# A change to a kernel

A Trainium2 kernel in raw Bass. Each change is traced through the code before it is run; then its result is given, and at the end why.

## The inputs

From the reference program:

~~~python
D_MODEL = 2048
BATCH = 1
SEQ = 256
DEPTH = 2
GRID_W = 64
CTX_LEN = 256
ROPE_THETA = 10000.0
Q_BLOCK = 128
LN_EPS = 1e-6
RMS_EPS = 1e-6
A_HEADS = 8
A_Q_LORA = 768
A_KV_LORA = 512
A_NOPE = 128
A_ROPE = 64
A_V = 128
A_SCALE = (A_NOPE + A_ROPE) ** -0.5
B_HEADS = 8
B_KV_HEADS = 2
B_GROUP = B_HEADS // B_KV_HEADS
B_HEAD_DIM = 128
B_SCALE = B_HEAD_DIM ** -0.5
A_WIDTH = A_HEADS * A_V
B_WIDTH = B_HEADS * B_HEAD_DIM
ATTN_WIDTH = A_WIDTH + B_WIDTH
ATTN_IN = A_Q_LORA + A_KV_LORA + A_ROPE + B_WIDTH + 2 * B_KV_HEADS * B_HEAD_DIM + ATTN_WIDTH
C_EXPAND = 2
C_WIDTH = C_EXPAND * D_MODEL
C_GROUPS = 16
C_GROUP_DIM = C_WIDTH // C_GROUPS
N_EVEN = (DEPTH + 1) // 2
N_ODD = DEPTH // 2
DEEPNORM_ALPHA = (2.0 * DEPTH) ** 0.25
DEEPNORM_BETA = (8.0 * DEPTH) ** -0.25
DEPTH_2 = 1
CHUNK = 64
D_MIX = D_MODEL
D_CONV = D_MIX // 2
D_SSM = D_MIX - D_CONV
CONV_WIDTH = 31
SSM_GROUP = 16
SSM_GROUPS = D_SSM // SSM_GROUP
SSM_STATE = 64
N_MEM = 256
MEM_HEADS = 4
EPS = 1e-6
def setup_inputs(seed=0):
    out = dict(first_inputs(seed))
    for name, value in second_inputs(seed + 1).items():
        if name != "x":
            out[name + "_2"] = value
    return out
def setup_inputs(seed=0):
    import zlib
    import numpy as np
    out = dict(_drawn_inputs(seed))
    spreads = {}
    factors = {'ctx': 7.685,
     'c_ctx': 4.068,
     'ada_b': 8.0,
     'ln_b': 3.04,
     'wq_b': 7.668,
     'q_lora_norm': 8.0,
     'kv_lora_norm': 8.0,
     'wkv_b': 3.464,
     'q_norm_b': 8.0,
     'k_norm_b': 8.0,
     'conv_ln_b_2': 4.048,
     'ssm_lam_re_2': 64.0,
     'norm_mem_g_2': 8.0,
     'mem_norm_g_2': 6.256,
     'norm_ffn_g_2': 8.0,
     'peer_w_q_2': 2.935,
     'peer_keys_2': 2.911,
     'peer_u_2': 3.246,
     'peer_v_2': 2.948}
    for name, (base, spread) in spreads.items():
        noise = np.random.default_rng([zlib.crc32(name.encode()), seed]).standard_normal(out[name].shape)
        drawn = base * np.exp(spread * noise) if base else spread * noise
        out[name] = __import__('jax').numpy.asarray(drawn.astype(out[name].dtype))
    for name, factor in factors.items():
        out[name] = (out[name] * factor).astype(out[name].dtype)
    return out
~~~

## The kernel

This version passes the check below. Parts that the changes do not touch are left out, as marked.

~~~python
from contextlib import ExitStack
import numpy as np
import concourse.bass as bass
from concourse import mybir
F32 = mybir.dt.float32
F32R = mybir.dt.float32r
U32 = mybir.dt.uint32
ACT = mybir.ActivationFunctionType
ALU = mybir.AluOpType
AX_X = mybir.AxisListType.X
P = 128
D = 2048
KD = D // P
SEQ = 256
NT = SEQ // P
EPS = 1e-6
ALPHA = (2.0 * 2) ** 0.25
Q_LORA, KV_LORA, ROPE_A, HEADS, HD = 768, 512, 64, 8, 128
KV_HEADS = 2
A_SCALE = (HD + ROPE_A) ** -0.5
B_SCALE = HD ** -0.5
# ... lines 22 to 26 left out
PAD = TAPS - 1
# ... lines 28 to 34 left out
HH = 2
# ... lines 36 to 52 left out
class Signal:
    def __init__(self, c, name, by=1):
        self.c, self.sem, self.by, self.value = c, c.ctx.enter_context(c.nc.semaphore(name)), by, 0
    def after(self, *names):
        self.value += self.by
        for name in names:
            assert name not in self.c.moments, name
            self.c.moments[name] = (self.sem, self.value)
        return self.sem
# ... lines 62 to 64 left out
        self.side, self.rate, self.owed = [], 1, 0.0
    def wait_ge(self, *moments):
        for m in moments:
            if m is None:
                continue
            if isinstance(m, Signal):
                sem, value = m.sem, m.value
            else:
                while m not in self.c.moments:
                    self.c.stuck[self.name] = m
                    yield None
                sem, value = self.c.moments[m]
            if self.passed.get(sem.name, 0) < value:
                self.eng.wait_ge(sem, value)
                self.passed[sem.name] = value
    def aside(self, n=None):
        if n is None:
            self.owed += self.rate
            n = int(self.owed)
            self.owed -= n
            if not n:
                return
        left = n or -1
        while self.side and left:
            for step in self.side[0]:
                if step:
                    left -= 1
                    break
                yield None
            else:
                self.side.pop(0)
# ... lines 96 to 99 left out
    def __init__(self, name, W, n0, n1, kc=8, starts=None, every=None, width=512, tiles=NT, rate=None, per=1, by_load=None):
        self.name, self.W, self.n0, self.n1, self.kc = name, W, n0, n1, kc
        self.tiles, self.rate, self.by_load = tiles, rate, by_load
        self.K = W.shape[0] // P
        self.blocks = [(n, min(width, n1 - n)) for n in starts or range(n0, n1, width)]
        self.chunks = list(range(0, self.K, kc))
# ... lines 106 to 114 left out
class Core:
    def __init__(self, nc, ctx, I, out):
        self.nc, self.ctx, self.I, self.out = nc, ctx, I, out
        self.moments, self.stuck = {}, {}
# ... lines 119 to 126 left out
        self.arena = self.sb("arena", [P, ARENA])
# ... lines 128 to 132 left out
        self.unit_kept, self.units, self.unit_next, self.unit_of = None, 2 * RING, 0, {}
# ... lines 134 to 136 left out
        self.lin = Banks([self.ps(f"lin{i}") for i in range(4)])
        self.aux_all = self.ctx.enter_context(nc.psum_tensor("aux", [P, 4 * 512], F32))
        self.aux = Banks([self.aux_all[:, i * 512:(i + 1) * 512] for i in range(4)])
        self.bank = {}
        self.ring_in = [Signal(self, f"ring_in{i}", 16) for i in range(2 * RING)]
        self.pe_full = Signal(self, "pe_bank_full")
        self.pe_used = Signal(self, "pe_weights_used")
        self.v_out = Signal(self, "dve_evicted")
# ... lines 145 to 147 left out
        self.a_out = Signal(self, "act_evicted")
# ... lines 149 to 151 left out
        self.ident = self.sb("ident", [P, P])
# ... lines 153 to 180 left out
        self.conv_rows = nc.dram_tensor("conv_rows", (D_CONV, SEQ + STEPS * STACK), F32, kind="Internal").ap()
        self.phases = nc.dram_tensor("phases", (S_TILES // S_BATCH, P, 2 * S_BATCH * SEQ), F32, kind="Internal").ap()
    def sb(self, name, shape, dt=F32):
# ... lines 184 to 205 left out
    def slot(self, load, *shape):
        n = 1
        for s in shape:
            n *= s
        ap = self.flat[:, self.unit_of[load] * UNIT:self.unit_of[load] * UNIT + n]
        return ap.rearrange("p (a b) -> p a b", a=shape[0]) if len(shape) == 2 else ap
    def col(self, name, j=None):
        a, w = COLS[name]
        return self.colpack[:, a:a + w] if j is None else self.colpack[:, a + j:a + j + 1]
# ... lines 215 to 227 left out
def sp_slot(c, load, units=2, at=None):
# ... lines 229 to 239 left out
    c.unit_of[load] = i
# ... lines 241 to 250 left out
        for ch in L.chunks:
# ... lines 252 to 259 left out
def pe_bank(c, banks, key):
    i = banks.next
    banks.next = (i + 1) % len(banks.banks)
    if banks.holder[i] is not None:
        yield from c.pe.wait_ge(("free", banks.holder[i]))
    banks.holder[i] = key
    c.bank[key] = banks.banks[i]
    return banks.banks[i]
# ... lines 268 to 273 left out
        for ch in L.chunks:
# ... lines 275 to 282 left out
                names += [("used", load)] if t == tiles[-1] else []
# ... lines 284 to 286 left out
def pe_cols(c, L, rhs, ready=lambda ch: ()):
# ... lines 288 to 292 left out
        for ch in L.chunks:
# ... lines 294 to 326 left out
def v_copy_out(c, key, dst, src):
    yield from c.v.wait_ge(("full", key))
    c.nc.vector.tensor_copy(dst, src()).then_inc(c.v_out.after(("free", key)), 1)
def a_copy_out(c, key, dst, src):
    yield from c.a.wait_ge(("full", key))
    c.nc.scalar.copy(dst, src()).then_inc(c.a_out.after(("free", key)), 1)
def rows_free(L, tiles, n0=None):
    return [("free", (L.name, n, t)) for n, _ in L.blocks for t in tiles]
# ... lines 335 to 341 left out
    load = (L.name, n, k - k % L.kc)
# ... lines 343 to 353 left out
    load = (L.name, n, k - k % L.kc)
# ... lines 355 to 370 left out
def pe_split_rows(c, L, x_names, lhs, x_turn=None, at={}, sums=1):
# ... lines 372 to 396 left out
                names += [("used", ("parts", L.name))] if t == L.tiles - 1 and i == L.last else []
# ... lines 398 to 403 left out
def pe_split_cols(c, L, x_name, rhs, x_turn=None, before=None, at={}):
# ... lines 405 to 440 left out
def pe_wide_cols(c, L, x_name, both, x_turn=None, at={}, hi_at=0):
# ... lines 442 to 473 left out
def a_first_halves(c, L, dst, ready=lambda b: (), func=None):
    def out(b):
        n, w = L.blocks[b]
        cols = [(j, dst((n - L.n0) // P + j)) for j in range(w // P)]
# ... lines 478 to 491 left out
            c.nc.vector.tensor_tensor(x, x, c.bank[key][:, SEQ:2 * SEQ], ALU.add).then_inc(c.v_out.after(("free", key)), 1)
    return out
class Job:
    def __init__(self, L, out, x_part=None, side=(), end=None, at={}):
        self.L, self.out, self.x_part, self.side, self.end, self.at = L, out, x_part, side, end, at
# ... lines 497 to 499 left out
    blocks = [(job, i) for job in jobs for i in range(job.L.last + 1)]
# ... lines 501 to 506 left out
        L = job.L
# ... lines 508 to 533 left out
    for load in c.parts_after:
# ... lines 535 to 541 left out
    for key, ks in turn_banks(name, nk, nt):
        yield from c.pe.wait_ge(*(ready(ks[0]) if callable(ready) else ready))
        bank = yield from pe_bank(c, c.aux, key)
# ... lines 545 to 551 left out
def turned(c, key, a, nt, f=P):
    return c.bank[key][0:f, a * nt * P:(a + 1) * nt * P]
def v_turn_out(c, name, dst, nk, nt, gain=None, shift=None, f=P):
    for b, (key, ks) in enumerate(turn_banks(name, nk, nt)):
# ... lines 556 to 567 left out
def a_turn_out(c, name, dst, nk, nt, gain=None, shift=None, f=P):
    for b, (key, ks) in enumerate(turn_banks(name, nk, nt)):
# ... lines 570 to 572 left out
        for a, k in enumerate(ks):
# ... lines 574 to 578 left out
            else:
                ins = c.nc.scalar.activation(dst(k), src, ACT.Identity, bias=shift(k), scale=gain(k))
        ins.then_inc(c.a_out.after(("free", key)), 1)
def turn_free(name, nk, nt):
    return [("free", key) for key, _ in turn_banks(name, nk, nt)]
def v_rstd(c, name, dst, src, mul, tmp, free=()):
# ... lines 585 to 603 left out
def v_row_moments(c, name):
    yield from c.v.wait_ge(c.v_step)
    for t in range(NT):
        ins = c.nc.vector.bn_aggr(c.mv[:, t, :], c.bn[:, t, :, :].rearrange("p a b -> p (a b)"))
# ... lines 608 to 610 left out
def v_layer_norm(c, name, src, dst):
    for t in range(NT):
        for j in range(4):
            ins = c.nc.vector.bn_stats(c.bn[:, t, j, :], src(t)[:, j * 512:(j + 1) * 512])
# ... lines 615 to 622 left out
def a_layer_norm(c, name, src, dst):
    yield from a_rstd(c, name, st_tmp(c, NT))
    yield from c.a.wait_ge(("bias", name))
    for n in range(0, D, 512):
        s = slice(n, n + 512)
        c.nc.scalar.activation(dst(1)[:, s], src(1)[:, s], ACT.Identity, bias=c.st[:, 40:41],
                               scale=c.st[:, 1:2]).then_inc(c.a_step.after(("normed", name, 1, n)), 1)
# ... lines 630 to 651 left out
def a_rms_rows(c, name, src, dst):
    yield from c.a.wait_ge(("rstd", name))
    for n in range(0, D, 512):
        s = slice(n, n + 512)
        c.nc.scalar.activation(dst(1)[:, s], src(1)[:, s], ACT.Identity,
                               scale=c.st[:, 1:2]).then_inc(c.a_step.after(("normed", name, 1, n)), 1)
def v_spread(c, name, col, dst, ready):
    for b in range(4):
        yield from c.v.wait_ge(*(ready if b == 0 else [("full", ("spread", name, b - 1))]))
        for j in range(4):
            ins = c.nc.vector.tensor_scalar(c.diag[:, j, :], c.ident[:, :], col[:, b * 4 + j:b * 4 + j + 1], None, ALU.mult)
        ins.then_inc(c.v_step.after(("diag", name, b)), 1)
        yield True
        key = ("spread", name, b)
        yield from c.v.wait_ge(("full", key))
        c.nc.vector.tensor_copy(dst[:, b * 512:(b + 1) * 512], c.bank[key][:, :]).then_inc(c.v_out.after(("free", key)), 1)
# ... lines 668 to 671 left out
        key = ("spread", name, b)
        bank = yield from pe_bank(c, c.aux, key)
# ... lines 674 to 714 left out
def v_modulated(c, layer, n):
    key, j = ("mod", layer, n), n // P
    yield from c.v.wait_ge(("full", key))
    m = c.mod[:, layer, j:j + 4, 0]
    scale = D <= n < 2 * D
# ... lines 720 to 728 left out
        key = ("mod", layer, n)
        bank = yield from pe_bank(c, c.aux, key)
# ... lines 731 to 747 left out
    act(t1, th, ACT.Sin, scale=0.5).then_inc(step.after(("ph", "sin")), 1)
def v_phases(c):
# ... lines 750 to 773 left out
    for out, x0, x1, op in ((t1, t1, t1, ALU.mult), (cs, t1, None, None), (t0, c.rho[:, :], cs, ALU.mult),
# ... lines 775 to 779 left out
        if out is cs:
            ins = vs(cs, x0, -2.0, 1.0, ALU.mult, ALU.add)
        elif op is None:
            ins = c.nc.vector.reciprocal(out, x0)
        elif isinstance(x1, float):
            ins = vs(out, x0, x1, None, op)
        else:
            ins = vt(out, x0, x1, op)
# ... lines 788 to 838 left out
MOD_WIDTH = 1024
# ... lines 840 to 845 left out
        self.L = Lin("mem_v_gap%d" % i, c.I["w_kv_mem_2"][0], n, n + GAP_WIDTH, kc=4, width=GAP_WIDTH)
# ... lines 847 to 861 left out
        key = (G.L.name, n, t)
# ... lines 863 to 871 left out
class MemoryInputs:
    def __init__(self, c):
        self.rows = c.ring[:, 0, :].rearrange("p (t d) -> p t d", t=NT)
        self.keys = c.at(16 * K1, KEY_STAGES * 2, SEQ)
        self.T, self.T_flat = c.at(24 * K1, KD, SEQ), c.at(24 * K1, KD * SEQ)
        parts = c.at_r(20 * K1, 2 * KD * SEQ)
        self.mem_both = parts.rearrange("p (a x) -> p a x", a=2)
        self.parts = [parts[:, 0:KD * SEQ], parts[:, KD * SEQ:]]
# ... lines 880 to 890 left out
def beside_memory():
    mods = [[("mod", b, i) for i in range(MOD_LOADS)] for b in range(MOD_BLOCKS)]
    beside = [[("norm", 0, i) for i in range(6)],
# ... lines 894 to 917 left out
    nc, pe, X = c.nc, c.pe, c.mem_in
# ... lines 919 to 947 left out
def v_mod_weights(c):
    nc, X = c.nc, c.mem_in
# ... lines 950 to 953 left out
    for w in range(2):
        ins = nc.vector.tensor_copy(X.cv[:, :, w], c.cv[:, w, :])
    ins.then_inc(c.v_mod.after("cv"), 1)
def v_beside(c):
    nc, v, X = c.nc, c.v, c.mem_in
    copied, added = mod_due(1), mod_due(3)
    for n, s in enumerate(beside_memory()):
# ... lines 961 to 973 left out
        if s[0] == "part" and s[1:4:2] == (0, 0):
# ... lines 975 to 977 left out
            for k in (4 * q + j for j in ks):
                x = c.attn.xT[0][:, k * SEQ:(k + 1) * SEQ]
                ins = nc.vector.tensor_scalar(x, x, c.mod[:, 0, 16 + k, 0:1], c.mod[:, 0, k, 0:1], ALU.mult, ALU.add)
            ins.then_inc(c.v_out.after(("shifted", q, 1)), 1)
        if s[0] == "part" and s[1:4:2] == (1, 0):
# ... lines 983 to 985 left out
            for j, k in enumerate(ks):
                k += 4 * q
                ins = nc.vector.tensor_scalar(c.attn.xT[w][:, k * SEQ:(k + 1) * SEQ], turned(c, key, j, NT),
# ... lines 989 to 993 left out
def v_modulated_both(c, b):
    key, j, n = ("mod0_cols", b), b * MOD_WIDTH // P, MOD_WIDTH // P
    yield from c.v.wait_ge(("full", key))
    m, scale = c.mod[:, 0, j:j + n, :], b * MOD_WIDTH >= D
# ... lines 998 to 1004 left out
    name, X = INPUTS[w], c.mem_in
# ... lines 1006 to 1014 left out
    name, X = INPUTS[w], c.mem_in
# ... lines 1016 to 1024 left out
def a_beside(c):
    nc, a, X = c.nc, c.a, c.mem_in
    for s in beside_memory():
# ... lines 1028 to 1039 left out
        if s[0] == "part":
            _, w, q, i = s
            name, xT = INPUTS[w], c.attn.xT[w]
            if w == 0 and i == 0:
                key, ks = turn_banks((name, q), 4, NT)[0]
                yield from a.wait_ge(("free", key), *[("modulated", b) for b in range(2 * D // MOD_WIDTH)])
                for k in (4 * q + j for j in ks):
                    x = xT[:, k * SEQ:(k + 1) * SEQ]
                    ins = nc.scalar.activation(x, x, ACT.Identity, bias=c.mod[:, 0, k, w:w + 1], scale=c.mod[:, 0, 16 + k, w:w + 1])
# ... lines 1049 to 1052 left out
            elif w and i == 0:
                key, ks = turn_banks((name, q), 4, NT)[i]
                yield from a.wait_ge(("full", key), *[("modulated", b) for b in range(2 * D // MOD_WIDTH)])
                for j, k in enumerate(ks):
                    k += 4 * q
                    ins = nc.scalar.activation(xT[:, k * SEQ:(k + 1) * SEQ], turned(c, key, j, NT), ACT.Identity,
# ... lines 1059 to 1069 left out
    sp.side = [sp_beside(c)]
# ... lines 1071 to 1080 left out
    pe, X = c.pe, c.mem_in
# ... lines 1082 to 1086 left out
    pe.side, pe.owed = [pe_beside(c)], 0.0
# ... lines 1088 to 1092 left out
    v, X = c.v, c.mem_in
# ... lines 1094 to 1101 left out
    v.side, v.owed = [v_beside(c)], 0.0
# ... lines 1103 to 1108 left out
def a_mem(c):
    a, nc, X = c.a, c.nc, c.mem_in
# ... lines 1111 to 1120 left out
    for q in range(4):
        key, ks = banks[2 * q + 1]
        yield from a.wait_ge(("full", key))
        for i, k in enumerate(ks):
            ins = nc.scalar.activation(X.T[:, k, :], turned(c, key, i, NT), ACT.Identity, scale=c.col("memn_g", k))
# ... lines 1126 to 1131 left out
    a.side, a.owed = [a_beside(c)], 0.0
# ... lines 1133 to 1159 left out
    yield from a_jobs(c, [Job(LK, keys_step, x_part, end=lambda: store_keys(len(LK.blocks) - 1)), Job(LV, out)])
# ... lines 1161 to 1179 left out
        self.parts = [[x_parts[:, 0:KD * SEQ], x_parts[:, KD * SEQ:]], [c.at_r((8 + 4 * a) * K1, KD * SEQ) for a in range(2)]]
# ... lines 1181 to 1199 left out
        self.qT = c.at(13 * K1, HEADS, SEQ)
# ... lines 1201 to 1228 left out
SLOT_STEPS, HEAD_STEPS = 5, 3
# ... lines 1230 to 1232 left out
    sp, X = c.sp, c.attn
    sp.owed = 0.0
    for L in X.lins:
# ... lines 1236 to 1249 left out
    nc, pe, X = c.nc, c.pe, c.attn
# ... lines 1251 to 1295 left out
        key = ("ka", 2 * g + h)
        bank = yield from pe_bank(c, c.lin, key)
# ... lines 1298 to 1303 left out
        key = ("va", g, t)
        bank = yield from pe_bank(c, c.lin, key)
# ... lines 1306 to 1314 left out
        key = ("scores", h, t)
        bank = yield from pe_bank(c, c.lin, key)
# ... lines 1317 to 1326 left out
        key = ("probT", h, t)
        bank = yield from pe_bank(c, c.aux, key)
# ... lines 1329 to 1334 left out
    key = ("mix", h)
    bank = yield from pe_bank(c, c.aux, key)
# ... lines 1337 to 1342 left out
        mm = c.nc.tensor.matmul(bank[:, 0:SEQ], v, X.probT(n)[:, k, :], start=(k == 0), stop=(k == 3))
# ... lines 1344 to 1349 left out
    S = sin.unsqueeze(1).broadcast_to([P, heads, half])
# ... lines 1351 to 1365 left out
    nc, v, X, step = c.nc, c.v, c.attn, c.v_step
# ... lines 1367 to 1386 left out
    nc, v, X, step = c.nc, c.v, c.attn, c.v_step
# ... lines 1388 to 1520 left out
def v_scores(c, X, n):
    h = head(n)
    scale = A_SCALE if h < HEADS else B_SCALE
# ... lines 1524 to 1565 left out
def a_attention(c):
    nc, a, X, step = c.nc, c.a, c.attn, c.a_step
    loaded = Signal(c, "qk_norm_in", 16)
# ... lines 1569 to 1626 left out
def a_exp(c, X, n):
    h = head(n)
    scale = A_SCALE if h < HEADS else B_SCALE
# ... lines 1630 to 1783 left out
def a_part_turn(c, name, x, hi, gain=None, shift=None):
    def part(q):
# ... lines 1786 to 1788 left out
        yield from c.a.wait_ge(*turn_free((name, q), 4, NT))
        a_high_of_x(c, name, q, x, hi)
    return part
def pe_transform(c, X):
    yield from c.pe.wait_ge(("dft", "in"))
    for b in range(KD // 2):
# ... lines 1795 to 1801 left out
        mm.then_inc(c.pe_full.after(("full", key)), 1)
        yield True
    yield from idle(TRANSFORM_STEPS - KD // 2)
def v_transform(c, X):
# ... lines 1806 to 1808 left out
    for b in range(KD // 2):
        q, key = b // 2, ("f_F", b)
        F = X.F[:, q % 2, :]
        yield from v.wait_ge(("full", key))
        for a in range(2):
            o = (b % 2 * 2 + a) * SEQ
            ins = nc.vector.tensor_scalar(F[:, o:o + SEQ], c.bank[key][:, a * SEQ:(a + 1) * SEQ],
                                          c.mod[:, 1, 16 + 2 * b + a, 0:1], None, ALU.mult)
        ins.then_inc(c.v_out.after(("free", key)), 1)
# ... lines 1818 to 1841 left out
def pe_channels(c, X, b):
    nc = c.nc
    for g in (2 * b, 2 * b + 1):
# ... lines 1845 to 1856 left out
        mm.then_inc(c.pe_full.after(("full", key)), 1)
# ... lines 1858 to 1861 left out
def v_channels(c, X, g):
# ... lines 1863 to 1869 left out
    nc.vector.tensor_tensor(y[:, :, 0:SIDE + 2:SIDE + 1], y[:, :, 0:SIDE + 2:SIDE + 1], even[:, :, 0:SIDE + 2:SIDE + 1],
                            ALU.mult).then_inc(c.v_out.after(("free", key)), 1)
# ... lines 1872 to 1910 left out
def a_cols_act(c, L, dst, func):
    def out(b):
        n, w = L.blocks[b]
        for j in range(0, w // P, 2):
            key = (L.name, n, j)
            yield from c.a.wait_ge(("full", key))
            c.nc.scalar.activation(dst((n - L.n0) // P + j), pairs(c.bank[key][:, :]), func).then_inc(
                c.a_out.after(("free", key)), 1)
    return out
def v_fourier(c):
# ... lines 1921 to 1926 left out
    def spread():
        yield from v.wait_ge(("used", ("parts", X.u_lin.name)))
# ... lines 1929 to 1940 left out
def a_fourier(c):
    nc, a, X = c.nc, c.a, c.fourier
    loaded = Signal(c, "dft_in", 16)
    nc.scalar.dma_start(X.dft, c.I["dft"].rearrange("(t p) n -> p t n", p=P)).then_inc(loaded.after(("dft", "in")), 16)
# ... lines 1945 to 1965 left out
class Mixer:
# ... lines 1967 to 2012 left out
    def cols(self, a, k):
        if a == 0:
            return self.hi[:, k * SEQ:(k + 1) * SEQ]
        return self.lo[k // 8][:, k % 8 * SEQ:(k % 8 + 1) * SEQ]
# ... lines 2017 to 2043 left out
def sp_stack(c, X, j0):
    place, first, n = ROW_GROUPS[j0]
    loaded = Signal(c, f"conv_rows{j0}", 16)
# ... lines 2047 to 2054 left out
def sp_mixer(c):
# ... lines 2056 to 2072 left out
    yield from c.sp.wait_ge(("used", last_load(L)))
# ... lines 2074 to 2083 left out
def pe_sums_in_turn(c, key, x, ready):
    bank = yield from pe_bank(c, c.aux, key)
    for j in range(NC):
        yield from c.pe.wait_ge(*ready(j))
        mm = c.nc.tensor.matmul(bank[:, 0:SEQ], c.mean[:, :], x[:, j, :], start=(j == 0), stop=(j == NC - 1))
        if j == NC - 1:
            mm.then_inc(c.pe_full.after(("full", key)), 1)
        yield True
def pe_state_inputs(c, X, k, j0):
# ... lines 2093 to 2103 left out
    mm.then_inc(c.pe_full.after(("full", ("bu", k, j0)), *names), 1)
def pe_states_out(c, X, k):
# ... lines 2106 to 2114 left out
    mm.then_inc(c.pe_full.after(("full", key), *names), 1)
# ... lines 2116 to 2134 left out
def pe_conv(c, X, j):
# ... lines 2136 to 2139 left out
    for g in range(STEPS):
        chunk = 2 * j + g // 4
        yield from pe.wait_ge(("tap", chunk))
        for i in range(4):
            mm = c.nc.tensor.matmul(bank[32 * i:32 * i + 32, 0:SEQ], X.taps[chunk][:, i, g % 4, :],
                                    rows[:, i, STACK * g:STACK * g + SEQ], start=(g == 0), stop=(g == STEPS - 1),
                                    skip_group_check=True)
        if g == STEPS - 1:
            mm.then_inc(c.pe_full.after(("full", ("conv", j)), ("used", ("conv_rows", j))), 1)
        if g % 4 == 3:
            yield from pe.aside(1)
def g_taps(c, X, chunk):
    cols = tap_columns(c, chunk)
    for i in range(4):
        ins = c.nc.gpsimd.tensor_tensor(X.taps[chunk][:, i, :, :], c.ident32[:, :].unsqueeze(1).broadcast_to([P, 4, 32]),
                                        cols[:, i, :].unsqueeze(2).broadcast_to([P, 4, 32]), ALU.mult)
    ins.then_inc(c.g_step.after(("tap", chunk)), 1)
    yield None
def a_taps(c, X, chunk):
    late = chunk + LATE_CHUNKS - len(X.taps)
    yield from c.a.wait_ge(("free", ("ys", 2 * late + 1)) if late >= 0 else ("used", ("parts", X.u_lin.name)))
    cols = tap_columns(c, chunk)
    for i in range(4):
        for g in range(4):
            ins = c.nc.scalar.activation(X.taps[chunk][:, i, g, :], c.ident32[:, :], ACT.Copy, scale=cols[:, i, g:g + 1])
    ins.then_inc(c.a_step.after(("tap", chunk)), 1)
# ... lines 2166 to 2204 left out
def pe_row_sums(c, name, x):
# ... lines 2206 to 2212 left out
    mm.then_inc(c.pe_full.after(("full", key)), 1)
# ... lines 2214 to 2299 left out
def v_mixer(c):
# ... lines 2301 to 2315 left out
    def conv_out(b):
# ... lines 2317 to 2320 left out
        else:
            for i in range(2):
                j = 2 * (b - 1) + 2 * i
                yield from v.wait_ge(("free", (L.name, n, 2 * i)), ("free", (L.name, L.blocks[b - 1][0], 2 * i)))
                cols = X.cpad[:, j:j + 2, PAD:PAD + SEQ]
                vt(cols, cols, pairs(X.sg[:, i, :]), ALU.mult).then_inc(step.after(("cpad", j // 2)), 1)
# ... lines 2327 to 2380 left out
def a_mixer(c):
    nc, a, X, step = c.nc, c.a, c.mixer, c.a_step
    U, L = X.u_lin, X.c_lin
    loaded = Signal(c, "s5_c_in", 16)
    a.side, a.owed = [], 0.0
    yield from a.wait_ge(("H", "post", 1))
    nc.scalar.activation(c.mean[:, :], c.ones[:, :], ACT.Copy, scale=1.0 / D_CONV).then_inc(step.after("mean"), 1)
    nc.scalar.dma_start(X.C.rearrange("p a b h -> p (a b h)"), c.I["s5_c"]).then_inc(loaded.after(("s5_c", "in")), 16)
# ... lines 2389 to 2396 left out
    def cols_out(b):
# ... lines 2398 to 2402 left out
        else:
            for i in range(2):
                key = (L.name, n, 2 * i)
                yield from a.wait_ge(("full", key), ("cpad", i) if b == 3 else None)
                nc.scalar.activation(X.sg[:, i, :], c.bank[key][:, :], ACT.Sigmoid).then_inc(c.a_out.after(("free", key)), 1)
    yield from a_jobs(c, [Job(U, states_out, x_part, at={1: lambda b: nothing() if b else a_gap_values_out(c, c.fourier.G)})])
    def conv_out(j):
        key = ("conv", j)
        yield from a.wait_ge(("full", key))
        nc.scalar.activation(X.convT[:, j, :], c.bank[key][:, 0:SEQ], ACT.Identity, bias=c.col("conv_b", j)).then_inc(
# ... lines 2413 to 2433 left out
    def conv_silu(half):
        for k in range(4 * half, 4 * half + 4):
            yield from a.wait_ge(("conv_normed", k // 2))
            nc.scalar.activation(X.convT[:, k, :], X.cen[:, k, :], ACT.Silu, bias=c.col("conv_ln_b", k),
                                 scale=c.col("conv_ln_g", k)).then_inc(
                step.after(*([("conv_silu", half)] if k % 4 == 3 else [])), 1)
    def high(q):
        g = GROUP_NORMS[q // 2][1]
        yield from a.wait_ge(("conv_silu", q) if q < 2 else ("gated", q - 2))
        for k in range(4 * q, 4 * q + 4):
            s = slice(k * SEQ, (k + 1) * SEQ)
            nc.scalar.activation(X.y_hi[:, s], X.y[:, s], ACT.Copy, scale=c.col(g, k % NC)).then_inc(
# ... lines 2446 to 2519 left out
def pe_ffn_rows(c):
    H, L = c.memory.H, c.memory.L
    return pe_part_turn(c, "ffn_x", lambda t: H[:, t, :], lambda k: added(L, k // 4))
def v_ffn_rows(c, q):
    X = c.experts
    return v_turn_out(c, ("ffn_x", q), lambda k: X.cols(4 * q + k), 4, NT, gain=lambda k: c.col("ffn_g", 4 * q + k))
def a_ffn_rows(c, q):
    X = c.experts
    return a_turn_out(c, ("ffn_x", q), lambda k: X.cols(4 * q + k), 4, NT, gain=lambda k: c.col("ffn_g", 4 * q + k))
def v_ffn_gained(c, q):
    X, L = c.experts, c.memory.L
    n, w = L.blocks[q]
    yield from c.v.wait_ge(("ffn_g", "in"), *added(L, q))
    for t in range(NT):
        c.nc.vector.tensor_tensor(X.hn[:, t, n:n + w], X.H[:, t, n:n + w], X.g_row[:, n:n + w], ALU.mult).then_inc(
            c.v_step.after(("ffn_gained", q, t)), 1)
# ... lines 2536 to 2541 left out
def a_mem_rows(c):
    X = c.memory
    return a_part_turn(c, "mem_x", X.x, X.hr[0], gain=lambda k: c.col("mem_g", k))
# ... lines 2545 to 2552 left out
def sp_memory(c):
    L = c.memory.L
    yield from sp_weights(c, c.memory.q_lin)
    loaded = Signal(c, "ffn_g_in", 16)
    for i, (n, w, ch) in enumerate((n, w, ch) for n, w in L.blocks for ch in L.chunks):
        yield from sp_load(c, (L.name, n, ch), L.src(n, w, ch), L.kc, w, units=L.units)
        if i == 3:
# ... lines 2560 to 2565 stand in the diff
    yield from g.wait_ge(*MEM_STORED, ("memv", "gap", 0), ("memv", "gap", 1), ("low", "mem_x", 3))
    c.nc.gpsimd.dma_start(X.KT, c.memk).then_inc(keys.after(("keys", "back")), 16)
    c.nc.gpsimd.dma_start(X.VV, c.memv).then_inc(values.after(("values", "back")), 16)
def pe_memory(c):
    nc, pe, X, KH = c.nc, c.pe, c.memory, c.memory.KH
    turn = only(3, 2, pe_mem_rows(c))
    def scores(h):
        yield from pe.wait_ge(("keys", "back"), ("free", (X.q_lin.name, X.q_lin.blocks[2 * h + 1][0], 1)))
        key = ("mem_scores", h)
        bank = yield from pe_bank(c, c.aux, key)
        for t in range(NT):
            for k in range(KH):
                mm = nc.tensor.matmul(bank[:, t * SEQ:(t + 1) * SEQ], X.qT[:, h * KH + k, t * P:(t + 1) * P],
                                      X.KT[:, h * KH + k, :], start=(k == 0), stop=(k == KH - 1))
        mm.then_inc(c.pe_full.after(("full", key)), 1)
    def turn_probs(h):
        key = ("mem_probT", h)
        bank = yield from pe_bank(c, c.aux, key)
# ... lines 2584 to 2588 left out
        mm.then_inc(c.pe_full.after(("full", key)), 1)
    def mix(h):
        yield from pe.wait_ge(("free", ("mem_probT", h)), ("values", "back"))
        for j in range(0, KH, 2):
# ... lines 2593 to 2599 left out
            mm.then_inc(c.pe_full.after(("full", key)), 1)
# ... lines 2601 to 2604 left out
def v_memory(c):
# ... lines 2606 to 2614 left out
    def largest(h):
# ... lines 2616 to 2620 left out
        for t in range(NT):
            yield from v.wait_ge(("mem_max", h, t), ("mem_x", "scale"))
# ... lines 2623 to 2652 left out
def a_memory(c):
# ... lines 2654 to 2656 left out
    def exponentials(h):
        key = ("mem_scores", h)
        for t in range(NT):
            yield from a.wait_ge(("mem_bias", h, t))
            names = [("mem_exp", h, t)] + ([("free", key)] if t == NT - 1 else [])
            nc.scalar.activation(X.prob[:, h % 2, t, :], c.bank[key][:, t * SEQ:(t + 1) * SEQ], ACT.Exp,
                                 bias=tmp(h, t)[:, 1:2], scale=X.scale[:, t:t + 1], accum_out=tmp(h, t)[:, 2:3]).then_inc(
                c.a_out.after(*names), 1)
    def mixed_out(h):
        key = ("mem_out", h, 0)
        yield from a.wait_ge(("full", key))
        nc.scalar.copy(X.oT[:, h * KH:h * KH + 2, :], pairs(c.bank[key][:, :])).then_inc(c.a_out.after(("free", key)), 1)
# ... lines 2669 to 2682 left out
class Experts:
    def __init__(self, c):
# ... lines 2685 to 2716 left out
        self.gate_skip = small[:, 14, 0:HH * TOPK]
# ... lines 2718 to 2724 left out
        self.buf_of = {}
        self.tables = (c.I["peer_u_2"][0], c.I["peer_v_2"][0])
        self.sums, self.added, self.diag_holder = {}, None, {}
    def diag_of(self, t, k):
        return sum(1 for j in range(k) if on_pe(t, j)) % 4
# ... lines 2730 to 2736 stand in the diff
WEIGHTS_BEHIND = 4
NO_ROW = 4 * E_KEYS * E_KEYS
def gather_order():
    scored = [(t, 0, k) for t in range(NT) for k in range(E_SLOTS)]
    added = [(t, 1, k) for t in range(NT) for k in range(E_SLOTS)]
    order = scored[:LAG]
    for n in range(len(added)):
        order.append(added[n])
# ... lines 2745 to 2756 left out
    return (done[0], done[2] // TOPK) if done in last else None
def choice_at(t, k):
    n = t * GROUPS + k // (HH * TOPK) + 1
    i = k % (HH * TOPK)
    if n == NT * GROUPS or i % 2 or i // 2 > 9:
# ... lines 2762 to 2767 stand in the diff
    return x.rearrange("p (h k) -> p h k", h=E_HEADS)
def sp_experts(c):
    sp, X = c.sp, c.experts
    for L in X.q_lins:
        yield from sp_weights(c, L)
    loaded, stored = Signal(c, "final_g_in", 16), Signal(c, "out_stored", 16)
    yield from sp.wait_ge(("used", last_load(X.q_lins[-1])))
    c.nc.sync.dma_start(X.f_row, c.I["final_norm_g_2"].partition_broadcast(P)).then_inc(loaded.after(("final_g", "in")), 16)
    for t in range(NT):
        for half in range(2):
            s = slice(half * D // 2, (half + 1) * D // 2)
            yield from sp.wait_ge(("out", t, half))
            c.nc.sync.dma_start(c.out[0, t * P:(t + 1) * P, s], X.H[:, t, s]).then_inc(
# ... lines 2781 to 2787 stand in the diff
        r = slice(sd * E_HALF, (sd + 1) * E_HALF)
        for h in range(n):
# ... lines 2790 to 2802 stand in the diff
            b = (h0 % HH + j) * P
            for k in range(L.kc):
                mm = c.nc.tensor.matmul(bank[:, j * SEQ:(j + 1) * SEQ], wt[:, k, b:b + P], X.cols(ch + k),
                                        start=(ch + k == 0 and j == 0), stop=(ch + k == L.K - 1), skip_group_check=True)
        names = [("full", ("query", h0))] if ch == L.chunks[-1] else []
        names += [("used", load)] if (h0 + n) % HH == 0 else []
        if names:
# ... lines 2810 to 2818 stand in the diff
        if h == HH:
            yield from pe_choose(c, X, 0, h)
    for t, h in X.later[1:]:
        yield from pe_choose(c, X, t, h)
    for n, (t, table, k) in enumerate(ORDER):
        if table == 0:
            continue
        if k == PE_ROWS[0]:
            X.sums[t] = []
            for b in range(4):
                bank = yield from pe_bank(c, c.lin, ("rows", t, b))
                X.sums[t].append(bank)
        if on_pe(t, k):
# ... lines 2832 to 2837 left out
            mm.then_inc(c.pe_full.after(("row_used", t, 1, k), *names), 1)
# ... lines 2839 to 2866 left out
def v_choose(c, X, t, h0, n=HH):
# ... lines 2868 to 2873 left out
    if (t, h0) in X.sc_of:
        yield from v.wait_ge(("scores", t, h0))
# ... lines 2876 to 2900 left out
    for f, sd, e in ((X.pif, 0, X.e1), (X.pjf, 1, X.e2)):
        for h in range(n):
            vt(X.eq[:, h], by_head(f)[:, h0 + h, :].unsqueeze(2).broadcast_to([P, TOPK, TOPK]), iota, ALU.is_equal).then_inc(
# ... lines 2904 to 2919 left out
    vt(gt, th, th[:, :, 0:1].broadcast_to([P, n, TOPK]), ALU.subtract).then_inc(step.after(("logits", t, h0)), 1)
    yield from v.wait_ge(("exps", t, h0))
# ... lines 2922 to 2932 left out
        nc.vector.tensor_copy(X.idx[:, t, ks], X.idxf[:, ks]).then_inc(step.after(*chosen), 1)
def a_choose(c, X, t, h0, n=HH):
    ks = slice(h0 * TOPK, (h0 + n) * TOPK)
    yield from c.a.wait_ge(("logits", t, h0))
    c.nc.scalar.activation(X.g[:, t, ks], X.g[:, t, ks], ACT.Exp, scale=X.rs[:, t:t + 1]).then_inc(c.a_step.after(("exps", t, h0)), 1)
# ... lines 2938 to 2952 stand in the diff
        due = weights_at(n)
        if due is not None:
            yield from v_weights(c, X, *due)
        if table == 0:
            yield from v_scored(c, X, t, k)
# ... lines 2958 to 2966 stand in the diff
            yield from v.wait_ge(("got", t, 1, k), X.added)
            if added_alone(t, k):
                yield from v.wait_ge(("row_used", t, 0, E_SLOTS - 1))
            added = c.aux_all[:, :] if added_alone(t, k) and k < LAST_DVE_ROW else X.H[:, t, :]
            nc.vector.scalar_tensor_tensor(out=added, in0=X.buf_of[t, 1, k], scalar=X.act[:, t, k:k + 1],
                                           in1=X.sum_at, op0=ALU.mult, op1=ALU.add).then_inc(
                c.v_out.after(("row_used", t, 1, k)), 1)
# ... lines 2974 to 3004 left out
def v_scored(c, X, t, k):
# ... lines 3006 to 3012 left out
    c.nc.vector.tensor_tensor_reduce(out=product, in0=buf, in1=hn, scale=1.0, scalar=0.0, op0=ALU.mult,
                                     op1=ALU.add, accum_out=X.act[:, t, k:k + 1]).then_inc(
        c.v_out.after(("row_used", t, 0, k)), 1)
def v_finish(c, X, t):
    nc, v, step = c.nc, c.v, c.v_step
    yield from v.wait_ge(("full", ("rows", t)), X.added)
    for b in range(4):
        s = slice(b * 512, (b + 1) * 512)
        nc.vector.tensor_tensor(X.H[:, t, s], X.H[:, t, s], X.sums[t][b][:, :], ALU.add).then_inc(
            c.v_out.after(("free", ("rows", t, b))), 1)
    yield from v_rms(c, ("out", t), (("out", t), "squares"), range(t, t + 1))
    yield from v.wait_ge(("final_g", "in"))
    for half in range(2):
        s = slice(half * D // 2, (half + 1) * D // 2)
        nc.vector.scalar_tensor_tensor(out=X.H[:, t, s], in0=X.H[:, t, s], scalar=c.st[:, t:t + 1], in1=X.f_row[:, s],
# ... lines 3028 to 3040 stand in the diff
        yield from a_copy_out(c, ("query", h), X.qT[:, h:h + HH, :], lambda: pairs(c.bank[("query", h)][:, :]))
        if h == HH:
            yield from a_key_scores(c, X, 0, h)
    for t, h in X.later[1:]:
        yield from a_key_scores(c, X, t, h)
    yield from a_hn_up(c, X, 0, [("free", key) for key in c.aux.holder])
    for n, (t, table, k) in enumerate(ORDER):
# ... lines 3048 to 3050 left out
        if table == 0:
            choice = choice_at(t, k)
            if choice is not None and choice[2] == 9:
                yield from a_choose(c, X, choice[0], choice[1] * HH)
            if k % TOPK == TOPK - 1:
                yield from a.wait_ge(("cubic", t, h))
                nc.scalar.activation(X.tanh, X.cube, ACT.Tanh, scale=(2.0 / 3.141592653589793) ** 0.5).then_inc(
# ... lines 3058 to 3061 left out
        if on_pe(t, k):
# ... lines 3063 to 3065 left out
            nc.scalar.activation(c.diag[:, q, :], c.ident[:, :], ACT.Copy, scale=X.act[:, t, k:k + 1]).then_inc(
# ... lines 3067 to 3073 left out
def a_key_scores(c, X, t, h0):
    out = X.sc_of[t, h0].rearrange("p (h s) n -> p h s n", s=2)
    if (t, h0) == X.later[-1]:
        yield from c.a.wait_ge(("idx", 0, HH - 1))
    for sd in range(2):
        key = ("key_scores", t, h0, sd)
        yield from c.a.wait_ge(("full", key))
        c.nc.scalar.copy(out[:, :, sd, :], c.bank[key][:, 0:HH * E_KEYS].rearrange("p (a b) -> p a b", a=HH)).then_inc(
            c.a_step.after(("free", key), *([("scores", t, h0)] if sd else [])), 1)
def a_hn_up(c, X, t, before):
    yield from c.a.wait_ge(*before)
    for b in range(4):
        c.nc.scalar.copy(c.aux_all[:, b * 512:(b + 1) * 512], X.hn[:, t, b * 512:(b + 1) * 512]).then_inc(
            c.a_step.after(*([("hn_up", t)] if b == 3 else [])), 1)
def last_load(L):
    return (L.name, L.blocks[-1][0], L.chunks[-1])
# ... lines 3090 to 3097 stand in the diff
            holder.pop(c.unit_of[(L.name, L.n0, ch)], None)
            holder[c.unit_of[(L.name, L.n0, ch)]] = ("used", (L.name, L.n0, ch))
    early, late = [q for q in range(len(X.bufs)) if q not in holder], list(holder)
    order = late + early
    for n, (t, table, k) in enumerate(ORDER):
# ... lines 3103 to 3245 left out
~~~

## The check

Each version is built for the chip and then run in the instruction-level simulator with its race detector on. The run must end, and the outputs must be finite and agree with the reference within bounds. A version can fail by a data race, a semaphore race, a deadlock, NaN or inf, wrong values, a read of memory that it has not written, or a refusal by the build. The simulator fills memory that was never written with NaN and refuses most reads of bytes that still belong to an earlier tile.

## Change 1, to the kernel above

~~~diff
--- before.py
+++ after.py
@@ -2560,6 +2560,7 @@
             yield from c.sp.wait_ge(("used", ("parts", c.memory.q_lin.name)))
             c.nc.sync.dma_start(c.experts.g_row, c.I["norm_ffn_g_2"][0].partition_broadcast(P)).then_inc(
                 loaded.after(("ffn_g", "in")), 16)
+            c.nc.sync.dma_start(c.experts.keys, c.I["keysT"]).then_inc(loaded.after(("keys", "in")), 16)
 def g_memory(c):
     g, X = c.g, c.memory
     values, keys = Signal(c, "mem_values_back", 16), Signal(c, "mem_keys_back", 16)
@@ -2730,7 +2731,13 @@
     def cols(self, k):
         return self.x[:, k * SEQ:(k + 1) * SEQ]
     def parts_turned(self, ch):
-        return [key for q in (ch // 4, ch // 4 + 1) for key in turn_free(("ffn_x", q), 4, NT)]
+        return [key for q in (ch // 4, ch // 4 + 1) for t in range(NT) for key in self.rows_turned(q, t)]
+    def rows_turned(self, q, t):
+        if q < KD // 4 - 1:
+            return turn_free(("ffn_x", q), 4, NT)
+        return [("free", ("last_rows", t, pair)) for pair in range(2)]
+    def queries_out(self, h, t):
+        return ("free", ("query", h) if h else ("query", 0, t))
 LAG = 2 * TOPK
 PE_ROWS = (1, 2, 3, 4, 5, 6, 7)
 PE_ROWS_ALONE = (0, 2, 5)
@@ -2762,6 +2769,8 @@
         return None
     return n // GROUPS, n % GROUPS, i // 2
 FIRST_ROUNDS = 2
+FIRST_CHOICE = 4
+HEAD_STEPS = 8
 def halves(x):
     return x.rearrange("p (h s k) -> p h s k", h=E_HEADS, s=2)
 def by_head(x):
@@ -2781,7 +2790,7 @@
                 stored.after(("out", "stored", t, half)), 16)
     yield from sp.wait_ge(("out", "stored", NT - 1, 1))
 def pe_choose(c, X, t, h0, n=HH):
-    yield from c.pe.wait_ge(("keys", "in"), *[("free", ("query", h)) for h in range(h0, h0 + n) if h < HH or h % HH == 0])
+    yield from c.pe.wait_ge(("keys", "in"), *[X.queries_out(h, t) for h in range(h0, h0 + n) if h < HH or h % HH == 0])
     for sd in range(2):
         key = ("key_scores", t, h0, sd)
         bank = yield from pe_bank(c, c.aux, key)
@@ -2790,13 +2799,48 @@
             mm = c.nc.tensor.matmul(bank[:, h * E_KEYS:(h + 1) * E_KEYS], X.qT[r, h0 + h, t * P:(t + 1) * P],
                                     X.keys[r, h0 + h, :], start=True, stop=True, skip_group_check=True)
         mm.then_inc(c.pe_full.after(("full", key)), 1)
-def pe_queries(c, X, h0, n, beside=None):
+def pe_last_rows(c, X, t):
+    L = c.memory.L
+    yield from c.pe.wait_ge(("free", (L.name, L.blocks[-1][0], t)))
+    for pair in range(2):
+        key = ("last_rows", t, pair)
+        bank = yield from pe_bank(c, c.aux, key)
+        for a in range(2):
+            k = KD - 4 + 2 * pair + a
+            mm = c.nc.tensor.transpose(bank[:, a * P:(a + 1) * P], X.H[:, t, k * P:(k + 1) * P], c.ident[:, :])
+        mm.then_inc(c.pe_full.after(("full", key)), 1)
+def v_last_rows(c, X, t):
+    key = ("last_rows", t, 0)
+    yield from c.v.wait_ge(("full", key))
+    for a in range(2):
+        k = KD - 4 + a
+        ins = c.nc.vector.tensor_scalar(X.cols(k)[:, t * P:(t + 1) * P], c.bank[key][:, a * P:(a + 1) * P], c.col("ffn_g", k),
+                                        None, ALU.mult)
+    ins.then_inc(c.v_out.after(("free", key)), 1)
+def a_last_rows(c, X, t):
+    key = ("last_rows", t, 1)
+    yield from c.a.wait_ge(("full", key))
+    for a in range(2):
+        k = KD - 2 + a
+        ins = c.nc.scalar.activation(X.cols(k)[:, t * P:(t + 1) * P], c.bank[key][:, a * P:(a + 1) * P], ACT.Identity,
+                                     scale=c.col("ffn_g", k))
+    ins.then_inc(c.a_out.after(("free", key)), 1)
+def pe_first_queries(c, X, t, at={}):
+    pe, L, key = c.pe, X.q_lins[0], ("query", 0, t)
+    bank = yield from pe_bank(c, c.lin, key)
+    for k in range(L.K):
+        load = (L.name, L.n0, k - k % L.kc)
+        if k in at:
+            yield from at[k]
+        yield from pe.wait_ge(("in", load), *X.rows_turned(k // 4, t))
+        mm = c.nc.tensor.matmul(bank[:, 0:P], c.slot(load, L.kc, HH * P)[:, k % L.kc, 0:P], X.cols(k)[:, t * P:(t + 1) * P],
+                                start=(k == 0), stop=(k == L.K - 1), skip_group_check=True)
+    mm.then_inc(c.pe_full.after(("full", key)), 1)
+def pe_queries(c, X, h0, n):
     pe, L = c.pe, X.q_lins[h0 // HH]
     bank = yield from pe_bank(c, c.lin, ("query", h0))
     for ch in L.chunks:
         load = (L.name, L.n0, ch)
-        if ch == L.chunks[-1] and beside is not None:
-            yield from beside
         yield from pe.wait_ge(("in", load), *X.parts_turned(ch))
         wt = c.slot(load, L.kc, HH * P)
         for j in range(n):
@@ -2810,9 +2854,12 @@
             mm.then_inc(c.pe_full.after(*names), 1)
 def pe_experts(c):
     nc, pe, X = c.nc, c.pe, c.experts
-    last_rows = pe_ffn_rows(c)(KD // 4 - 1)
-    for h in range(HH):
-        yield from pe_queries(c, X, h, 1, None if h else last_rows)
+    yield from pe_first_queries(c, X, 0, {4: pe_last_rows(c, X, 0)})
+    yield from pe_last_rows(c, X, 1)
+    yield from pe_choose(c, X, 0, 0, 1)
+    yield from pe_first_queries(c, X, 1)
+    for h in range(1, HH):
+        yield from pe_queries(c, X, h, 1)
         yield from pe_choose(c, X, 0, h, 1)
     for h in range(HH, E_HEADS, HH):
         yield from pe_queries(c, X, h, HH)
@@ -2938,15 +2985,15 @@
 def v_experts(c):
     nc, v, X, step = c.nc, c.v, c.experts, c.v_step
     vt = nc.vector.tensor_tensor
-    yield from v_ffn_rows(c, KD // 4 - 1)
-    yield from v_ffn_gained(c, KD // 4 - 1)
+    yield from v_last_rows(c, X, 0)
     yield from v_rms(c, "ffn_x", ("y_mem", "squares"))
     nc.vector.tensor_copy(X.rs, c.st[:, 0:NT]).then_inc(step.after(("ffn_x", "scale")), 1)
-    for h in range(HH):
-        if h == 0:
-            yield from v_copy_out(c, ("query", h), X.qT[:, h, :], lambda: c.bank[("query", h)][:, 0:SEQ])
-        v.side = [v_choose(c, X, 0, h, 1)]
-        yield from v.aside(0)
+    yield from v_copy_out(c, ("query", 0, 0), X.qT[:, 0, 0:P], lambda: c.bank[("query", 0, 0)][:, 0:P])
+    yield from v_last_rows(c, X, 1)
+    v.side = [v_choose(c, X, 0, 0, 1)]
+    yield from v.aside(FIRST_CHOICE)
+    yield from v_ffn_gained(c, KD // 4 - 1)
+    v.side += [v_choose(c, X, 0, h, 1) for h in range(1, HH)]
     for n, (t, table, k) in enumerate(ORDER):
         if (table, k) == (1, 0):
             X.sum_at = X.H[:, t, :]
@@ -2958,9 +3005,9 @@
             if k % TOPK == TOPK - 1:
                 yield from v_cubic(c, X, t, k // TOPK)
             choice = choice_at(t, k)
-            if choice is not None:
-                if choice[2] == 0:
-                    v.side = [v_choose(c, X, choice[0], choice[1] * HH)]
+            if choice is not None and choice[2] == 0:
+                v.side.append(v_choose(c, X, choice[0], choice[1] * HH))
+            if choice is not None or (t == 0 and k < HEAD_STEPS):
                 yield from v.aside(1)
             continue
         if not on_pe(t, k):
@@ -3028,13 +3075,14 @@
                                        op0=ALU.mult, op1=ALU.mult).then_inc(step.after(("out", t, half)), 1)
 def a_experts(c):
     nc, a, X = c.nc, c.a, c.experts
-    loaded = Signal(c, "keys_in", 16)
-    nc.scalar.dma_start(X.keys, c.I["keysT"]).then_inc(loaded.after(("keys", "in")), 16)
-    yield from a_ffn_rows(c, KD // 4 - 1)
+    yield from a_last_rows(c, X, 0)
     yield from a_rstd(c, "ffn_x", st_tmp(c, NT))
-    yield from a.wait_ge(("ffn_gained", KD // 4 - 1, NT - 1), ("ffn_x", "scale"))
+    yield from a_last_rows(c, X, 1)
+    yield from a.wait_ge(("ffn_gained", 0, NT - 1))
+    yield from a_copy_out(c, ("query", 0, 1), X.qT[:, 0, P:SEQ], lambda: c.bank[("query", 0, 1)][:, 0:P])
     for h in range(1, HH):
         yield from a_copy_out(c, ("query", h), X.qT[:, h, :], lambda: c.bank[("query", h)][:, 0:SEQ])
+    yield from a.wait_ge(("ffn_gained", KD // 4 - 1, NT - 1), ("ffn_x", "scale"))
     for h in range(HH):
         yield from a_choose(c, X, 0, h, 1)
     for h in range(HH, E_HEADS, HH):
@@ -3090,8 +3138,10 @@
 def g_experts(c):
     g, X = c.g, c.experts
     got = [Signal(c, f"gather{i}", 16) for i in range(len(X.bufs))]
-    yield from g.wait_ge(("used", last_load(c.memory.L)), ("used", ("parts", c.memory.L.name)),
-                         ("in", last_load(X.q_lins[-1])))
+    yield from g.wait_ge(("used", last_load(c.memory.L)), ("used", ("parts", c.memory.L.name)))
+    while last_load(X.q_lins[-1]) not in c.unit_of:
+        c.stuck["g"] = last_load(X.q_lins[-1])
+        yield None
     holder = {}
     for L in X.q_lins:
         for ch in L.chunks:
~~~

### Trace

1. Hunks in order.
 - `sp_memory`: adds a second DMA on the sync queue, `c.experts.keys <- keysT`, incrementing the Signal `loaded` ("ffn_g_in") that the `g_row` DMA also uses.
 - `Experts`: `rows_turned` and `queries_out`; `parts_turned` goes through `rows_turned`.
 - Constants `FIRST_CHOICE = 4`, `HEAD_STEPS = 8`.
 - `pe_choose`: its query wait goes through `queries_out`.
 - New `pe_last_rows`, `v_last_rows`, `a_last_rows` (aux banks, keys `("last_rows", t, pair)`) and `pe_first_queries` (lin banks, keys `("query", 0, t)`); `beside` is removed.
 - `pe_experts`, `v_experts`, `a_experts`: new order; the old keys DMA and its Signal "keys_in" are removed.
 - The scored loop: `v.side.append`, and extra `aside(1)` for t = 0, k < 8.
 - `g_experts`: the wait on `("in", last q load)` becomes a wait at emission for `unit_of`.

2. Does `("last_rows", t, pair)` cover all of the last four columns? pair 0 gives k = 12, 13 (DVE), pair 1 gives k = 14, 15 (ACT: `KD - 2 + a`). On PE, k = `KD - 4 + 2 * pair + a` gives 12, 13 and 14, 15. Each token half writes `[t*P:(t+1)*P]`. All four columns and both halves are written, and `rows_turned(3, t)` waits for both pairs.

3. First query, t = 0: the lin bank group starts at k = 0. At k = 4 the generator emits two pairs of transposes into aux banks, which are different 2 KiB banks, so the open group's written-bits stay. At k = 12 PE waits for both `last_rows` frees of t = 0. DVE's first work is `v_last_rows(0)` and ACT's is `a_last_rows(0)`, so nothing stands in front of them. Each of the two generators in `at` and the plain call is used once. This part closes on `yield from at[k]` being ahead of the k = 12 wait.

4. Is the weight slot released properly? `pe_first_queries` marks no `("used", load)`. `pe_queries` for h = 1 marks it when `(h0 + n) % HH == 0`, i.e. (1 + 1) % 2 = 0. PE issues it after both halves of head 0, and matmuls complete in program order. Column slice `0:P` of the slot is head 0 and `b = P` is head 1. Correct.

5. Query copy: DVE writes `qT[:, 0, 0:P]`, ACT writes `qT[:, 0, P:SEQ]`. Query copy reads: choice (0, 0) reads tokens 0 to 127 and waits for `("query", 0, 0)`; choice (1, 0) waits for `("query", 0, 1)`. No caller is left for the name `("query", 0)` in the printed lines, since `queries_out` maps h = 0 elsewhere. All operands are fp32 and PSUM reads are by DVE and ACT only, which is legal.

6. ACT: `a_rstd`, `a_last_rows(1)`, the wait for `("ffn_gained", 0, 1)`, copies, then `("ffn_gained", 3, 1)`, then `a_choose(0, 0)`. DVE issues `v_ffn_gained(3)` after `aside(4)`. So the first four steps of `v_choose(0, 0)` must not reach its wait on `("exps", 0, 0)`, which only `a_choose` can meet. The passing loop gives a choice ten steps, with `a_choose` issued at step 9. ACT must also pass `("cubic", t, h)` at k = 15 before reaching k = 18. That suggests a late `exps` wait, at least with n = 2.

7. Then does `v_scored(c, X, 0, 0)` find its row? The gather for it needs `idx` of head 0. `aside(0)` formerly ran the choice to its end (`left = n or -1`), whereas `aside(4)` stops after four true steps and nothing drains the rest before the loop. The printed final `tensor_copy(X.idx...)` stands below the `exps` wait. If that is the only idx copy, DVE waits for a gather that waits for DVE, a deadlock. But that copy is indented under something in left-out lines 2922 to 2932, and lines 2904 to 2919 may hold an earlier copy for n = 1. The yields of `v_choose` are also left out. This stays a serious possibility, not a shown fault.

8. Gather side: `g_experts` still waits for `("used", last_load(c.memory.L))` and the parts. Buffers held by q loads get a `("used", load)` wait through `holder`. The dropped `in` wait guarded only emission for `unit_of`, which the new loop replaces; units without a q load were last used by `memory.L`. Closed by those `holder` lines.

9. The moved keys DMA, memory first: it now lands during the memory phase, when `c.experts.keys` might overlay a memory buffer. The layout (lines 2685 to 2716) is left out, so its overlap cannot be judged. It does follow `("used", ("parts", q_lin))`, like `g_row`.

10. The same DMA, semaphore: `Signal.after` gives `("ffn_g", "in")` the value 16 and `("keys", "in")` the value 32 on one semaphore, `ffn_g_in`. Both DMAs are issued back to back by the sync queue:
 `... g_row ... loaded.after(("ffn_g", "in")), 16`
 `... keys ... loaded.after(("keys", "in")), 16`
 No wait stands between them, so both are in flight.

11. Who waits for what? `v_ffn_gained` waits for `("ffn_g", "in")`, i.e. semaphore >= 16, then reads `X.g_row`. A DMA's 16 is made of separate +1 writes by engines that finish independently. The Trainium skill's DMA page says that two DMAs in flight sharing one semaphore break such a wait, since early completions of the later DMA fill the count; it also says completion is not FIFO per issuing engine. For example, 12 increments from `g_row` and 4 from `keys` give 16 with part of `g_row` missing.

12. Could something make the first wait safe? It would need the keys DMA issued after `g_row` has landed, or the waiting engine already ordered after both loads. The `wait_ge` on SP precedes `g_row` only, and the keys line follows it directly. The wait for 32 in `pe_choose` is sound, being the full total. By contrast `stored` in `sp_experts` carries four DMAs but is waited for only at its last value in the printed lines, and `g_memory` uses separate Signals `values` and `keys`. Before the change each of these two loads had its own Signal too. So on SP nothing keeps the two loads apart, on printed lines alone.

13. Weighing: the shared `ffn_g_in` semaphore with an intermediate wait at 16 is shown in the printed lines. The `aside(4)` question would be met earlier, when the program is emitted, if the idx copy really lies behind `exps` for head 0, but it rests on left-out lines. An overlap of `keys` with memory buffers is a smaller risk. The forecast is that the race detector reports a semaphore race on `ffn_g_in`, with a deadlock as the second candidate.

Verdict before the run: it fails with a semaphore race (chance of passing: 8 in 100).

### Result

The version failed with a data race.

~~~text
RaceCondition: Single-core race (core 0)
READ(arena) without proper synchronization with prior op WRITE(arena) which is DVE instruction #2506, but this READ is only synchronized with DVE instructions through #2505.
Prior Instruction I-22369 : DVE TensorTensor wait:S[dve_evicted]>=304 out=[dt.float32@arena_set+5632:[[30720, 128], [1, 512]]] in=[dt.float32@arena_set+1536:[[30720, 128], [1, 512]], dt.float32@arena_set+13824:[[30720, 128], [1, 512]]] op=AluOpType.mult  update:S[dve_step]++1
Current Instruction I-22437 : DVE TENSOR_TENSOR_REDUCE wait:S[gather6]>=16 out=[dt.float32@ring_set+12288:[[16384, 128], [1, 2048]], dt.float32@arena_set+25856:[[30720, 128], [1, 1]]] in=[dt.float32@ring_set+12288:[[16384, 128], [1, 2048]], dt.float32@arena_set+4096:[[30720, 128], [1, 2048]], 0, 1] isa_opcode=174 verify=True op_name=TENSOR_TENSOR_REDUCE rd1_en=True subdim=0 shape=CustomDveShape.TTSS imm2=0.0 row=1 perf_max=0 stateful=False 
~~~

## Trying a fix

The prior write is the DVE multiply of `v_ffn_gained(c, KD // 4 - 1)` for t = 0: it fills arena 5632 to 6143, the last 512 columns of the `hn` row at 4096 to 6143. The current instruction, `v_scored`'s product, reads that row. It waits for gather6 and covers DVE only through #2505, one short of #2506. The change moved `v_ffn_gained` behind `aside(FIRST_CHOICE)`, directly before the loop; formerly the rms and the choices' waits followed it. Queue order does not make a DVE read after write safe. One DVE wait for the t = 1 moment covers both writes and every later product. The load of `keys` also shares `ffn_g_in` with a wait for 16, so as a caution it gets its own Signal.

~~~diff
--- before.py
+++ after.py
@@ -2554,5 +2554,5 @@
     L = c.memory.L
     yield from sp_weights(c, c.memory.q_lin)
-    loaded = Signal(c, "ffn_g_in", 16)
+    loaded, keys_in = Signal(c, "ffn_g_in", 16), Signal(c, "keys_in", 16)
     for i, (n, w, ch) in enumerate((n, w, ch) for n, w in L.blocks for ch in L.chunks):
         yield from sp_load(c, (L.name, n, ch), L.src(n, w, ch), L.kc, w, units=L.units)
@@ -2561,5 +2561,5 @@
             c.nc.sync.dma_start(c.experts.g_row, c.I["norm_ffn_g_2"][0].partition_broadcast(P)).then_inc(
                 loaded.after(("ffn_g", "in")), 16)
-            c.nc.sync.dma_start(c.experts.keys, c.I["keysT"]).then_inc(loaded.after(("keys", "in")), 16)
+            c.nc.sync.dma_start(c.experts.keys, c.I["keysT"]).then_inc(keys_in.after(("keys", "in")), 16)
 def g_memory(c):
     g, X = c.g, c.memory
@@ -2994,4 +2994,5 @@
     yield from v.aside(FIRST_CHOICE)
     yield from v_ffn_gained(c, KD // 4 - 1)
+    yield from v.wait_ge(("ffn_gained", KD // 4 - 1, NT - 1))
     v.side += [v_choose(c, X, 0, h, 1) for h in range(1, HH)]
     for n, (t, table, k) in enumerate(ORDER):
~~~

The new wait names a `v_step` moment issued just before it, so it cannot deadlock and orders both `hn` writes ahead of all products. The separate Signal replaces the removed "keys_in", so the semaphore count equals the passing kernel's. The remaining risk lies in left-out lines: `v_choose` is now spread over the first products, and scratch or `idx` reads there may lack a wait that full draining used to supply. Passing is somewhat more likely than not. Chance of passing: 68 in 100.

The patched version passed the check.

The run confirms the DVE wait as the cure, on the simulator only, since the patched version was not run on a chip. It orders slightly more than the race needs: a product of t = 0 now also waits for the gain of t = 1. The separate Signal for `keys` was not tested alone. One place is left to mend: `HEAD_STEPS = 8` still replaces the 3 of `SLOT_STEPS, HEAD_STEPS = 5, 3`.

## Why change 1 failed

The rule that decides, from the check's message, is that program order on DVE does not count as synchronization. Before the change, DVE's own waits in `v_rms`, which followed the gain, already covered it.

On a chip, the Trainium skill's Vector engine page says that DRAIN does not make a same-engine read-after-write safe. It also measured that one intervening DVE op removed the staleness, and the t = 1 multiply stands between here. Harm is therefore not settled (not run).

The trace in hindsight. No step followed the moved `yield from v_ffn_gained(c, KD // 4 - 1)` to its DVE reader. Step 6 wrote down the new order but checked it only for deadlock. The failing version's `v_experts` has no DVE wait between the gain and the loop. Step 1 listed `HEAD_STEPS = 8` as a plain new constant and missed that it redefines the `HEAD_STEPS` of 3 printed earlier.

Step 7's deadlock did not occur: the first run reached a product that waits on a gather, so indices for it were likely available without the postponed `exps` part, and the patched version ran to its end.

Steps 10 to 12 describe rightly that the two loads share `ffn_g_in`, and the page's warning about two DMAs in flight on one semaphore stands as a general one, but the steps did not follow which loads DVE is already ordered after when it waits for 16. Step 13 made it the forecast, but the first run reported a data race instead. The patched version separates the Signals, so its pass does not show how the check judges the sharing. The error was to treat the warning as the checker's verdict and to look no further for data races.

To carry over. When a producer is moved behind work whose later waits used to cover it, list each reader, those on the same engine included, and find a wait that reaches the producer's new increment.
